# A change to a kernel

A Trainium2 kernel in raw Bass. Each change is traced through the code before it is run; then its result is given, and at the end why.

## The inputs

From the reference program:

~~~python
D_MODEL = 1024
BATCH = 1
SEQ = 2048
DEPTH = 2
CHUNK = 64
N_A_LAYERS = DEPTH // 2
N_B_LAYERS = DEPTH - N_A_LAYERS
RET_HEADS = 4
RET_QK_DIM = D_MODEL // RET_HEADS
RET_V_DIM = 2 * RET_QK_DIM
RET_WIDTH = RET_HEADS * RET_V_DIM
SWA_HEADS = 16
SWA_KV_HEADS = 2
SWA_GROUP = SWA_HEADS // SWA_KV_HEADS
SWA_HEAD_DIM = 64
SWA_WIDTH = SWA_HEADS * SWA_HEAD_DIM
WINDOW = 128
WINDOW_CHUNKS = WINDOW // CHUNK
ROPE_THETA = 10000.0
EPS = 1e-6
NEG_INF = -1e30
kernel_name = "yoco_retention_swa_sink_hybrid"
_drawn_inputs = setup_inputs
def setup_inputs(seed: int = 0) -> dict:
    key = jax.random.key(seed)
    ks = jax.random.split(key, 12)
    f32 = jnp.float32
    x = jax.random.normal(ks[0], (BATCH, SEQ, D_MODEL), f32)
    ret_norm = 1.0 + 0.02 * jax.random.normal(ks[1], (N_A_LAYERS, D_MODEL), f32)
    ret_w_in = jax.random.normal(ks[2], (N_A_LAYERS, D_MODEL, 2 * D_MODEL + 2 * RET_WIDTH), f32) * D_MODEL ** -0.5
    ret_w_out = jax.random.normal(ks[3], (N_A_LAYERS, RET_WIDTH, D_MODEL), f32) * RET_WIDTH ** -0.5
    kv_norm = 1.0 + 0.02 * jax.random.normal(ks[4], (D_MODEL,), f32)
    w_kv = jax.random.normal(ks[5], (D_MODEL, 2 * SWA_KV_HEADS * SWA_HEAD_DIM), f32) * D_MODEL ** -0.5
    swa_norm = 1.0 + 0.02 * jax.random.normal(ks[6], (N_B_LAYERS, D_MODEL), f32)
    swa_w_in = jax.random.normal(ks[7], (N_B_LAYERS, D_MODEL, 2 * SWA_WIDTH), f32) * D_MODEL ** -0.5
    swa_sinks = 2.0 + jax.random.normal(ks[8], (N_B_LAYERS, SWA_HEADS), f32)
    swa_w_out = jax.random.normal(ks[9], (N_B_LAYERS, SWA_WIDTH, D_MODEL), f32) * SWA_WIDTH ** -0.5
    final_norm = 1.0 + 0.02 * jax.random.normal(ks[10], (D_MODEL,), f32)
    return {"x": x, "ret_norm": ret_norm, "ret_w_in": ret_w_in, "ret_w_out": ret_w_out,
            "kv_norm": kv_norm, "w_kv": w_kv, "swa_norm": swa_norm, "swa_w_in": swa_w_in,
            "swa_sinks": swa_sinks, "swa_w_out": swa_w_out, "final_norm": final_norm}
def setup_inputs(seed=0):
    import zlib
    import numpy as np
    out = dict(_drawn_inputs(seed))
    spreads = {}
    factors = {'kv_norm': 8.0, 'swa_norm': 8.0, 'swa_sinks': 8.0, 'final_norm': 2.923}
    for name, (base, spread) in spreads.items():
        noise = np.random.default_rng([zlib.crc32(name.encode()), seed]).standard_normal(out[name].shape)
        drawn = base * np.exp(spread * noise) if base else spread * noise
        out[name] = __import__('jax').numpy.asarray(drawn.astype(out[name].dtype))
    for name, factor in factors.items():
        out[name] = (out[name] * factor).astype(out[name].dtype)
    return out
~~~

## The kernel

This version passes the check below. Parts that the changes do not touch are left out, as marked.

~~~python
from contextlib import ExitStack
import numpy as np
import concourse.bass as bass
from concourse import mybir
F32 = mybir.dt.float32
F32R = mybir.dt.float32r
I32 = mybir.dt.int32
ALU = mybir.AluOpType
ACT = mybir.ActivationFunctionType
AX_X = mybir.AxisListType.X
P = 128
SEQ, D = 2048, 1024
BT = 512
BLOCKS = SEQ // BT
TT = BT // P
KT = D // P
HEADS, DK, DV = 4, 256, 512
RC = 256
SH, SKV, SD = 16, 2, 64
CH = 64
NCH = BT // CH
EPS = 1e-6
RSQRT_STEPS = 15
NEG = -1e30
# ... lines 25 to 31 stand in the diff
        self.unit, self.credit = unit, credit
        self.total = HEADS * head + post
class Place:
    def __init__(self, section, b=0, h=None):
        self.section, self.b, self.h = section, b, h
    def __call__(self, c, n):
# ... lines 38 to 40 left out
        if self.section == "post":
            base += HEADS * c.head
        assert base > 0
        value = self.b * (c.total * c.unit) + base * c.unit
# ... lines 45 to 51 stand in the diff
        def count(name, **kw):
            return Count(ctx.enter_context(nc.semaphore(name)), **kw)
        ps = ctx.enter_context(nc.psum_tensor("ps", [P, 8, 512], F32))
        raw = [sb(f"raw{i}", [P, CHUNK]) for i in range(2)]
        whi = [sb(f"whi{i}", [P, CHUNK], F32R) for i in range(2)]
        wlo = [sb(f"wlo{i}", [P, CHUNK], F32R) for i in range(2)]
        hres = sb("hres", [P, TT, D])
        xhi = sb("xhi", [P, KT, BT], F32R)
        xlo = sb("xlo", [P, KT, BT], F32R)
# ... lines 61 to 65 left out
        cosa = sb("cosa", [P, 2, BT])
# ... lines 67 to 69 left out
        gain = sb("gain", [P, 3, KT])
# ... lines 71 to 96 left out
        fr = sb("fr", [P, 12288], F32R)
        qhl = [fr[:, i * 1024:(i + 1) * 1024].rearrange("p (d t) -> p d t", d=2) for i in range(2)]
        khl = [fr[:, 2048 + i * 1024:2048 + (i + 1) * 1024].rearrange("p (d t) -> p d t", d=2) for i in range(2)]
        shl = [fr[:, 2048 + i * 1024:2048 + (i + 1) * 1024].rearrange("p (c k q) -> p c k q", c=2, k=2) for i in range(2)]
        kthl = [fr[:, 4096 + i * 1024:4096 + (i + 1) * 1024].rearrange("p (t d) -> p t d", t=TT) for i in range(2)]
# ... lines 102 to 109 stand in the diff
        sinp = ff[:, 1024:2048].rearrange("p (d t) -> p d t", d=2)
        on = ff[:, 0:2048].rearrange("p (t e) -> p t e", t=TT)
        sg = ff[:, 2048:4096].rearrange("p (t e) -> p t e", t=TT)
        krot = ff[:, 4096:5120].rearrange("p (d t) -> p d t", d=2)
        smask = ff[:, 5120:6144].rearrange("p (c k) -> p c k", c=2)
# ... lines 115 to 126 stand in the diff
        squares = ff[:, 0:4096].rearrange("p (t d) -> p t d", t=TT)
# ... lines 128 to 133 stand in the diff
        ropes_loaded = count("ropes_loaded", post=2, unit=16, credit=2)
# ... lines 135 to 139 left out
        sq_added = count("x_squares_added", post=7, credit=7)
# ... lines 141 to 147 left out
        x_hi = count("x_hi", post=16, credit=8)
        x_lo = count("x_lo", post=16, credit=8)
# ... lines 150 to 156 stand in the diff
        rrow_done = count("inverse_rms_row_stored", post=1)
# ... lines 158 to 174 left out
        a_new = count("state_new", head=2, credit=1)
        r_hi = count("r_hi", head=2)
        r_lo = count("r_lo", head=2)
# ... lines 178 to 195 left out
        kv_mm = count("kv_tile", post=3)
# ... lines 197 to 206 left out
        q2_parts = count("q_rope_products", post=16)
# ... lines 208 to 214 stand in the diff
        qk_masked = count("qk_masked", post=2)
# ... lines 216 to 223 left out
        p_tr = count("probabilities_transposed", post=16)
# ... lines 225 to 231 stand in the diff
        h2_add = count("h_added_window", post=8, credit=5)
# ... lines 233 to 235 left out
        INITS, CONSTS = 7, 5
        passed = ctx.enter_context(nc.semaphore("waits_passed"))
        block = ctx.enter_context(nc.Block())
        def chunk_view(c, kt):
            return [w[c % 2][:, :].rearrange("p (k n) -> p k n", k=kt) for w in (whi, wlo)]
        @block.sync
        def _(sp):
            for dst, src in ((idt[:, :], ident), (tri[:, :], mask), (rcol[:, :], ret_cols),
                             (gain[:, :, :], gains), (sink[:, :, :], sinks)):
                sp.dma_start(dst, src).then_inc(consts.sem, 16)
            def load_chunk(at, c, src, width=CHUNK):
                sp.wait_ge(w_split.sem, at(w_split, c - 1))
                sp.dma_start(raw[c % 2][:, 0:width], src).then_inc(w_loaded[c % 2].sem, 16)
            sp.wait_ge(inits.sem, INITS)
            with sp.Fori(0, BLOCKS) as b:
                with sp.Fori(0, HEADS) as h:
                    at = Place("head", b, h)
                    for c in range(HEAD_CHUNKS):
# ... lines 254 to 264 stand in the diff
            pool.memset(kwin[:, :, :, :], 0.0).then_inc(inits.sem, 1)
# ... lines 266 to 269 left out
            for n, c in enumerate(credited):
# ... lines 271 to 282 stand in the diff
            def x_root(at):
# ... lines 284 to 286 left out
            with pool.Fori(0, BLOCKS) as b:
                with pool.Fori(0, HEADS) as h:
                    at = Place("head", b, h)
                    for c in range(HEAD_CHUNKS):
                        split_chunk(at, c)
                        if c == 5:
                            pool.wait_ge(o_var.sem, at(o_var, 1))
# ... lines 294 to 300 stand in the diff
            def three(dst, lhs, rhs, start, stop):
                pe.matmul(dst, lhs[0], rhs[0], start=start, stop=False)
                pe.matmul(dst, lhs[0], rhs[1], start=False, stop=False)
                return pe.matmul(dst, lhs[1], rhs[0], start=False, stop=stop)
            def over_tokens(t, bank, c, width, xs, first_kt, kts, start, stop):
                w = chunk_view(c, kts)
                for k in range(kts):
# ... lines 308 to 319 stand in the diff
                pe.wait_ge(sq_added.sem, at(sq_added, 7))
                for t in range(TT):
                    mm = pe.matmul(ps[:, 0, t:t + 1], sqacc[:, t * P:(t + 1) * P], ones[:, 0:1], start=True, stop=True)
# ... lines 323 to 328 left out
            pe.wait_ge(consts.sem, 16 * CONSTS)
# ... lines 330 to 332 left out
            with pe.Fori(0, BLOCKS) as b:
                with pe.Fori(0, HEADS) as h:
# ... lines 335 to 426 left out
                    for n in range(2):
                        pe.wait_ge(w_split.sem, at(w_split, 7 + n))
                        w = chunk_view(6 + n, 4)
                        for t in range(TT):
# ... lines 431 to 434 left out
                            mm.then_inc(out_mm.sem if t < 3 else w_used.sem, 1)
# ... lines 436 to 439 left out
                for k in range(KT):
                    if k == 4:
                        pe.wait_ge(h_add.sem, at(h_add, 0))
# ... lines 443 to 465 stand in the diff
                        mm.then_inc(w_used.sem, 1)
                def transpose_q(i, t):
                    pe.wait_ge(q2_rot.sem, at(q2_rot, 2 * (4 * i + t + 1)))
                    for f in range(4):
                        tr = pe.transpose(ps[:, (4 if i == 0 else 0) + t, f * P:(f + 1) * P],
                                          qrot[:, f * P:(f + 1) * P], idt[:, :])
                    tr.then_inc(q2_tr.sem, 1)
                pe.wait_ge(w_split.sem, at(w_split, Q0 + 1))
# ... lines 474 to 484 left out
                pe.wait_ge(w_split.sem, at(w_split, Q0 + 2))
# ... lines 486 to 488 left out
                query_tile(0, 1, 2)
# ... lines 490 to 507 stand in the diff
                    i, n = divmod(s, NCH)
                    if n == 0:
# ... lines 510 to 517 stand in the diff
                                       qt[:, i, n, 2 * r:2 * r + 2, :].rearrange("p f c -> p (f c)"),
                                       kwin[:, :, n // 2:n // 2 + step + 1:step, :], start=True, stop=True)
                    mm.then_inc(qk.sem, 1)
# ... lines 521 to 536 left out
                def window_out(n, half, t):
# ... lines 538 to 541 left out
                    if t == 3:
                        mm.then_inc(w_used.sem, 1)
                    elif half == 1:
                        mm.then_inc(o2_mm.sem, 1)
                def filler(s):
# ... lines 547 to 552 stand in the diff
                        if s == 2:
                            pe.wait_ge(w_split.sem, at(w_split, Q1 + 2))
# ... lines 555 to 567 stand in the diff
                        scores(s)
# ... lines 569 to 573 left out
                pe.wait_ge(w_split.sem, at(w_split, O0 + 2))
                pe.wait_ge(e_done.sem, at(e_done, 16))
                pe.wait_ge(y2.sem, at(y2, 32))
# ... lines 577 to 589 left out
        def _(act):
# ... lines 591 to 595 left out
            def load_xt(i, blk):
                act.dma_start(xt[:, 4 * i:4 * i + 4, :],
                              x_t[bass.ds(blk * P, P), i * 4 * BT:(i + 1) * 4 * BT].rearrange("p (k t) -> p k t", k=4)
                              ).then_inc(xt_loaded[i].sem, 16)
            def load_ropes(blk):
                act.dma_start(cosa[:, :, :], rope_a[bass.ds(blk * P, P), :].rearrange("p (a t) -> p a t", a=2)).then_inc(ropes_loaded.sem, 16)
                act.dma_start(cosb[:, :, :], rope_b[bass.ds(blk * P, P), :].rearrange("p (a t) -> p a t", a=2)).then_inc(ropes_loaded.sem, 16)
# ... lines 603 to 614 stand in the diff
                    act.wait_ge(xn_done.sem, at(xn_done, k + 1))
                    act.activation(xhi[:, k, :], xt[:, k, :], ACT.Copy, scale=gain[:, 0, k:k + 1]).then_inc(x_hi.sem, 1)
            load_xt(0, 0)
# ... lines 618 to 620 left out
            act.wait_ge(consts.sem, 16 * CONSTS)
# ... lines 622 to 624 left out
            with act.Fori(0, BLOCKS) as b:
                with act.Fori(0, HEADS) as h:
# ... lines 627 to 640 stand in the diff
                    act.wait_ge(s_mm.sem, at(s_mm, 2))
                    for c in range(2):
                        act.wait_ge(s_masked.sem, at(s_masked, c + 1))
                        act.activation(shl[0][:, c].rearrange("p k q -> p (k q)"), smask[:, c, :], ACT.Copy).then_inc(s_hi.sem, 1)
                    for t in range(TT):
                        if t < 3:
                            act.wait_ge(v_mm.sem, at(v_mm, t + 1))
                        else:
                            act.wait_ge(w_used.sem, at(w_used, 4))
                        act.sem_inc(passed, 1)
                        act.activation(vhl[0][:, t, :], ps[:, t, :], ACT.Copy, scale=col(t)).then_inc(v_hi.sem, 1)
# ... lines 652 to 663 left out
                    for t in range(TT):
                        if t < 3:
                            act.wait_ge(g_mm.sem, at(g_mm, t + 1))
                        else:
                            act.wait_ge(w_used.sem, at(w_used, 6))
# ... lines 669 to 671 left out
                    yt_to_hi(3)
# ... lines 673 to 680 stand in the diff
                act.wait_ge(v_carry.sem, at(v_carry, 1))
                for t in range(TT):
                    act.activation(vwin[:, 0, 1, t, :], ps[:, t, P:2 * P], ACT.Copy, scale=rstd[:, t:t + 1]).then_inc(v2_hi.sem, 1)
                act.wait_ge(k_tr.sem, at(k_tr, 1))
                act.wait_ge(k_carry.sem, at(k_carry, 1))
                for g in range(SKV):
                    rows = slice(g * SD, (g + 1) * SD)
                    for odd in range(2):
                        act.activation(kwin[rows, g, 6 * odd:6 * odd + 4, :],
                                       ps[rows, 0, :].rearrange("p (t o c) -> p t o c", t=TT, o=2)[:, :, odd, :],
                                       ACT.Copy).then_inc(k_win.sem, 1)
                act.wait_ge(rrow_mm.sem, at(rrow_mm, 1))
                act.activation(rrow, ps[:, 1, :], ACT.Copy).then_inc(rrow_done.sem, 1)
                def store_q(i, t):
                    act.wait_ge(q2_tr.sem, at(q2_tr, 4 * i + t + 1))
# ... lines 696 to 708 stand in the diff
                    if s >= 1 and s < 17:
# ... lines 710 to 712 left out
                        act.activation(pthl[0][:, (s - 1) % 2, :], ps[:, 6, :], ACT.Copy).then_inc(pt_hi.sem, 1)
                    if s < 16:
# ... lines 715 to 720 left out
                        act.wait_ge(sd_done.sem, at(sd_done, s + 1))
# ... lines 722 to 742 stand in the diff
                act.dma_start(fn[:, :], fnorm.partition_broadcast(P)).then_inc(fn_loaded.sem, 16)
                square_sums(at, 4)
                for t in range(TT):
                    act.wait_ge(fin.sem, at(fin, t + 1))
                    act.dma_start(out[bass.ds(b * BT + t * P, P), :], hres[:, t, :]).then_inc(out_stored.sem, 16)
# ... lines 748 to 753 left out
        def _(dve):
            def less_hi(dst, src, hi, c):
                return dve.tensor_tensor(dst, src, hi.bitcast(F32), ALU.subtract).then_inc(c.sem, 1)
            def scaled_less_hi(dst, src, scale, hi, c):
                return dve.scalar_tensor_tensor(dst, src, scale, hi.bitcast(F32), ALU.mult, ALU.subtract).then_inc(c.sem, 1)
            def inverse_root(at, n, squares):
# ... lines 760 to 767 left out
                for i in range(3):
                    src, dst = nwb, rstd if i == 2 else nwb
# ... lines 770 to 809 left out
            with dve.Fori(0, BLOCKS) as b:
                with dve.Fori(0, HEADS) as h:
                    at = Place("head", b, h)
# ... lines 813 to 820 stand in the diff
                        dve.tensor_tensor(sinp, ps[:, 2 * n:2 * n + 2, :], cosa[:, 1:2, :].broadcast_to(both), ALU.mult).then_inc(rope_mul.sem, 1)
                        dve.wait_ge(rope_mul.sem, at(rope_mul, 2 * n + 2))
                        dve.tensor_tensor(dst[:, 0, :], rot[:, 0, :], sinp[:, 1, :], ALU.subtract).then_inc(rope_rot.sem, 1)
                        dve.tensor_tensor(dst[:, 1, :], rot[:, 1, :], sinp[:, 0, :], ALU.add).then_inc(rope_rot.sem, 1)
                    dve.wait_ge(ropes_loaded.sem, at(ropes_loaded, 0))
                    dve.wait_ge(w_used.sem, at(w_used, 1))
# ... lines 827 to 831 left out
                    dve.wait_ge(w_used.sem, at(w_used, 2))
                    rope(1, krot)
# ... lines 834 to 839 stand in the diff
                    for c in range(2):
                        dve.wait_ge(s_mm.sem, at(s_mm, c + 1))
                        dve.tensor_tensor(smask[:, c, :], ps[:, 4 + c, :], tri[:, :], ALU.mult).then_inc(s_masked.sem, 1)
# ... lines 843 to 909 left out
# ... lines 910 to 923 stand in the diff
                                      ps[:, 0:4, 0:P].rearrange("p t (g c) -> p t g c", g=4),
                                      cosb[:, a, :].rearrange("p (t c) -> p t c", t=TT).unsqueeze(2).broadcast_to([P, TT, 4, 32]),
                                      ALU.mult).then_inc(k_parts.sem, 1)
# ... lines 927 to 929 left out
                dve.tensor_tensor(r[:, :, 0, :], r[:, :, 0, :], q[:, :, 1, :], ALU.subtract).then_inc(k_rot.sem, 1)
# ... lines 931 to 937 left out
                def rope_q(i, t):
                    m = 4 * i + t
# ... lines 940 to 946 stand in the diff
# ... lines 947 to 949 left out
                    else:
                        dve.wait_ge(q2_rot.sem, at(q2_rot, 2 * m))
                    src = ps[:, (4 if i == 0 else 0) + t, :].rearrange("p (g c) -> p g c", c=32)
                    r, q = qrot, qsin
                    for dst, a in ((r, 0), (q, 1)):
                        dve.tensor_tensor(dst.rearrange("p (g c) -> p g c", c=32), src,
                                          cosb[:, a, t * 32:(t + 1) * 32].unsqueeze(1).broadcast_to([P, 16, 32]),
                                          ALU.mult).then_inc(q2_parts.sem, 1)
                    dve.wait_ge(q2_parts.sem, at(q2_parts, 2 * m + 2))
                    r, q = halves(r, 8), halves(q, 8)
# ... lines 960 to 974 stand in the diff
                    src = ps[:, 4 + s % 2, :].rearrange("p (j k) -> p j k", j=4)
                    dve.wait_ge(qk.sem, at(qk, s + 1))
                    if n == 0:
                        dve.wait_ge(nprev_set.sem, at(nprev_set, 0))
                        dve.tensor_scalar(src[:, :, CH:2 * CH], src[:, :, CH:2 * CH], nprev[:, 0:1], None, ALU.add).then_inc(qk_masked.sem, 1)
# ... lines 980 to 983 left out
                    dve.tensor_reduce(mx[:, :], src, AX_X, ALU.max).then_inc(mx_done.sem, 1)
# ... lines 985 to 989 left out
                def probabilities(s):
# ... lines 991 to 997 left out
                    dve.tensor_tensor(probs[:, s % 2], probs[:, s % 2], rinv[:, :].unsqueeze(2).broadcast_to([P, 4, P]), ALU.mult).then_inc(p_done.sem, 1)
                def gate(s):
                    i, n = divmod(s, NCH)
# ... lines 1001 to 1009 stand in the diff
                for s in range(18):
                    if s < 16:
                        row_max(s)
                    if 1 <= s < 17:
                        dve.wait_ge(pt_hi.sem, at(pt_hi, s))
                        less_hi(pthl[1][:, (s - 1) % 2, :], ps[:, 6, :], pthl[0][:, (s - 1) % 2, :], pt_lo)
# ... lines 1016 to 1030 stand in the diff
                def add_to_h2(n, t):
                    if t < 3:
                        dve.wait_ge(o2_mm.sem, at(o2_mm, 3 * n + t + 1))
                    else:
                        dve.wait_ge(w_used.sem, at(w_used, O0 + 3 + n))
# ... lines 1036 to 1056 left out
def tables():
# ... lines 1058 to 1063 left out
    rope_a = cs.reshape(P, 2, BLOCKS, BT).transpose(2, 0, 1, 3).reshape(BLOCKS * P, 2 * BT)
    cs = np.stack(rope(SD), axis=0)
    rope_b = cs.reshape(2, BLOCKS, TT, P, 32).transpose(1, 3, 0, 2, 4).reshape(BLOCKS * P, 2 * TT * 32)
    j, k, i = np.arange(P)[:, None, None], np.arange(2)[None, :, None], np.arange(RC)[None, None, :]
    mask = (k * P + j <= i).astype(np.float32).reshape(P, 2 * RC)
    cols = np.zeros((P, HEADS, 16))
    for h in range(HEADS):
        g = 1.0 - 2.0 ** (-5.0 - h)
        for t in range(TT):
            row = (t % 2) * P + np.arange(P)
# ... lines 1074 to 1078 left out
def lay_out(inputs):
# ... lines 1080 to 1082 left out
    qh, vh = slice(0, 4), slice(4, 8)
    chunks = []
    for h in range(HEADS):
        chunks += [a[:, :, h * DK:(h + 1) * DK], a[:, :, D + h * DK:D + (h + 1) * DK]]
        for base in (2 * D, 2 * D + HEADS * DV):
            chunks += [a[:, s, base + h * DV:base + (h + 1) * DV] for s in (qh, vh)]
        chunks += [o[:, 4 * h:4 * h + 4, n * 512:(n + 1) * 512] for n in range(2)]
    swa = inputs["swa_w_in"][0].reshape(D, 2, SKV, SH // SKV, SD).transpose(0, 1, 3, 2, 4).reshape(D, 2 * D)
# ... lines 1091 to 1110 stand in the diff
    from concourse.bass_utils import run_bass_kernel_spmd as run
    nc = bacc.Bacc("TRN2", target_bir_lowering=False, num_devices=1, dynamic_dma_scratch_size=1024)
    given = {k: np.asarray(v) for k, v in inputs.items()}
# ... lines 1114 to 1117 left out
    build(nc, out=res, **aps)
    r = run(nc, [{f"in_{k}": v for k, v in arrays.items()}], core_ids=[0])
    return r.results[0]["out_0"].reshape(1, SEQ, D)
~~~

## The check

Each version is built for the chip and then run in the instruction-level simulator with its race detector on. The run must end, and the outputs must be finite and agree with the reference within bounds. A version can fail by a data race, a semaphore race, a deadlock, NaN or inf, wrong values, a read of memory that it has not written, or a refusal by the build. The simulator fills memory that was never written with NaN and refuses most reads of bytes that still belong to an earlier tile.

## Change 1, to the kernel above

~~~diff
--- before.py
+++ after.py
@@ -25,7 +25,9 @@
 CHUNK = 2048
 HEAD_CHUNKS = 8
 POST_CHUNKS = 14
-KV_A, KV_B, Q0, G0, Q1, O0 = 0, 1, 2, 4, 8, 10
+KV, Q0, Q1, O0 = 0, 1, 5, 10
+GATE_CHUNK = [3, 3, 4, 4, 7, 7, 8, 9]
+HALF_CHUNKS = (8, 9)
 class Count:
     def __init__(self, sem, head=0, post=0, unit=1, credit=0):
         self.sem, self.head, self.post = sem, head, post
@@ -45,7 +47,7 @@
         if self.section == "head" and c.head:
             value = value + self.h * (c.head * c.unit)
         return value
-def build(nc, x, x_t, stream, kv_stream, rope_a, rope_b, mask, ident, ret_cols, gains, sinks, fnorm, out):
+def build(nc, x, x_t, stream, rope_a, rope_b, mask, ident, ret_cols, gains, sinks, fnorm, out):
     with ExitStack() as ctx:
         def sb(name, shape, dt=F32):
             return ctx.enter_context(nc.sbuf_tensor(name, shape, dt))
@@ -102,8 +104,7 @@
         vhl = [fr[:, 6144 + i * 2048:6144 + (i + 1) * 2048].rearrange("p (t e) -> p t e", t=TT) for i in range(2)]
         ythl = [fr[:, 6144 + i * 2048:6144 + (i + 1) * 2048].rearrange("p (e t) -> p e t", e=4) for i in range(2)]
         rhl = [fr[:, 10240 + i * 1024:10240 + (i + 1) * 1024].rearrange("p (d e) -> p d e", d=2) for i in range(2)]
-        kvx = [fr[:, i * 4096:(i + 1) * 4096].rearrange("p (k t) -> p k t", k=KT) for i in range(2)]
-        y2hl = kvx
+        y2hl = [fr[:, i * 4096:(i + 1) * 4096].rearrange("p (k t) -> p k t", k=KT) for i in range(2)]
         pthl = [fr[:, 8192 + i * 1024:8192 + (i + 1) * 1024].rearrange("p (a c) -> p a c", a=2) for i in range(2)]
         ff = sb("ff", [P, 10240])
         rot = ff[:, 0:1024].rearrange("p (d t) -> p d t", d=2)
@@ -115,12 +116,13 @@
         qt = ff[:, 0:4096].rearrange("p (i n f c) -> p i n f c", i=2, n=NCH, f=4)
         sgt = ff[:, 4096:8192].rearrange("p (f t) -> p f t", f=KT)
         probs = ff[:, 8192:9216].rearrange("p (a j k) -> p a j k", a=2, j=4)
-        rrow = ff[:, 8192:8704]
+        rrow = cosa[:, 0, :]
         rdiag = ff[:, 8704:9216].rearrange("p (t k) -> p t k", t=TT)
         qrot = ff[:, 9216:9728]
         qsin = ff[:, 9728:10240]
         fn = ff[:, 9216:10240]
         xt = ff[:, 0:4096].rearrange("p (k t) -> p k t", k=KT)
+        held = ff[:, 0:2048].rearrange("p (f t) -> p f t", f=4)
         sqacc = ff[:, 8192:8704]
         xrow = sqacc
         sqtmp = ff[:, 9216:10240].rearrange("p (a t) -> p a t", a=2)
@@ -128,6 +130,7 @@
         consts = count("consts_loaded")
         inits = count("memory_initialised")
         w_loaded = [count(f"w_loaded{i}", head=4, post=7, unit=16) for i in range(2)]
+        w_scaled = count("w_scaled", post=10)
         w_hi = count("w_hi", head=8, post=14)
         w_split = count("w_split", head=8, post=14, credit=2)
         w_used = count("w_used", head=8, post=14, credit=2)
@@ -150,7 +153,6 @@
         sq_sum = count("sq_sum", post=8)
         rsqrt_step = count("rsqrt_step", post=2 * RSQRT_STEPS)
         ht_done = count("h_transposed", post=8)
-        kvx_lo = count("kvx_lo", post=8)
         cosb_scaled = count("cosb_scaled", post=1)
         rdiag_done = count("inverse_rms_spread", post=1)
         rrow_mm = count("inverse_rms_row", post=1)
@@ -208,7 +210,7 @@
         q2_rot = count("q_rotated", post=16)
         q2_tr = count("q_transposed", post=8)
         q2_out = count("q_stored", post=8)
-        g2_mm = count("gate_tile", post=4)
+        g2_mm = count("gate_tile", post=3)
         g2_scaled = count("gate_scaled", post=8)
         g2_silu = count("gate_silu", post=8)
         qk = count("qk", post=16)
@@ -225,7 +227,8 @@
         pt_hi = count("pt_hi", post=16)
         pt_lo = count("pt_lo", post=16)
         pv = count("pv", post=16)
-        y2 = count("gated", post=32)
+        y2 = count("pv_read", post=32)
+        y2_gated = count("held_gated", post=4)
         y2_hi = count("y2_hi", post=8)
         y2_lo = count("y2_lo", post=8)
         o2_mm = count("window_out_tile", post=6)
@@ -254,11 +257,13 @@
                         load_chunk(at, c, stream[bass.ds(h * (HEAD_CHUNKS * P) + c * P, P), :])
                 at = Place("post", b)
                 for c in range(POST_CHUNKS):
-                    if c < 2:
-                        load_chunk(at, c, kv_stream[c * P:(c + 1) * P, :], CHUNK // 2)
+                    row = HEADS * HEAD_CHUNKS + c - (c > HALF_CHUNKS[0])
+                    src = stream[row * P:(row + 1) * P, :]
+                    if c in HALF_CHUNKS:
+                        half = c - HALF_CHUNKS[0]
+                        load_chunk(at, c, src[:, half * CHUNK // 2:(half + 1) * CHUNK // 2], CHUNK // 2)
                     else:
-                        first = (HEADS * HEAD_CHUNKS + c - 2) * P
-                        load_chunk(at, c, stream[first:first + P, :])
+                        load_chunk(at, c, src)
         @block.gpsimd
         def _(pool):
             pool.memset(state[:, :], 0.0).then_inc(inits.sem, 1)
@@ -271,12 +276,28 @@
                 pool.memset(junk[:, n:n + 1], 0.0).then_inc(c.sem, c.credit * c.unit)
             pool.memset(junk[:, len(credited):len(credited) + 1], 0.0).then_inc(inits.sem, 1)
             pool.wait_ge(inits.sem, INITS)
+            pool.wait_ge(consts.sem, 16 * CONSTS)
             def split_chunk(at, c, width=CHUNK):
                 pool.wait_ge(w_loaded[c % 2].sem, at(w_loaded[c % 2], c // 2 + 1))
                 pool.wait_ge(w_used.sem, at(w_used, c - 1))
                 pool.sem_inc(passed, 1)
                 src = raw[c % 2][:, 0:width]
                 hi, lo = whi[c % 2][:, 0:width], wlo[c % 2][:, 0:width]
+                pool.tensor_scalar(hi, src, 1.0, 1.0, ALU.mult, ALU.mult).then_inc(w_hi.sem, 1)
+                pool.wait_ge(w_hi.sem, at(w_hi, c + 1))
+                pool.tensor_tensor(lo, src, hi.bitcast(F32), ALU.subtract).then_inc(w_split.sem, 1)
+            def split_chunk_with_gain(at, c, norm, first_kt, kts, width=CHUNK):
+                pool.wait_ge(w_loaded[c % 2].sem, at(w_loaded[c % 2], c // 2 + 1))
+                pool.wait_ge(w_used.sem, at(w_used, c - 1))
+                pool.sem_inc(passed, 1)
+                src = raw[c % 2][:, 0:width]
+                hi, lo = whi[c % 2][:, 0:width], wlo[c % 2][:, 0:width]
+                tiles = src.rearrange("p (k n) -> p k n", k=kts)
+                for k in range(kts):
+                    ins = pool.tensor_scalar(tiles[:, k, :], tiles[:, k, :], gain[:, norm, first_kt + k:first_kt + k + 1], 1.0, ALU.mult, ALU.mult)
+                ins.then_inc(w_scaled.sem, 1)
+                pool.wait_ge(w_scaled.sem, at(w_scaled, c + 1))
+                pool.sem_inc(passed, 1)
                 pool.tensor_scalar(hi, src, 1.0, 1.0, ALU.mult, ALU.mult).then_inc(w_hi.sem, 1)
                 pool.wait_ge(w_hi.sem, at(w_hi, c + 1))
                 pool.tensor_tensor(lo, src, hi.bitcast(F32), ALU.subtract).then_inc(w_split.sem, 1)
@@ -294,7 +315,12 @@
                             pool.tensor_tensor(ors[:, :], ov2[:, :], mhalf[:, :], ALU.pow).then_inc(o_rstd.sem, 1)
                 at = Place("post", b)
                 for c in range(POST_CHUNKS):
-                    split_chunk(at, c, CHUNK // 2 if c < 2 else CHUNK)
+                    if c >= O0:
+                        split_chunk(at, c)
+                    elif c in (Q0, Q0 + 1, Q1, Q1 + 1):
+                        split_chunk_with_gain(at, c, 2, 4 * ((c - Q0) % 2), 4)
+                    else:
+                        split_chunk_with_gain(at, c, 1 if c == KV else 2, 0, KT, CHUNK // 2 if c in HALF_CHUNKS else CHUNK)
                 x_root(at)
         @block.tensor
         def _(pe):
@@ -308,12 +334,6 @@
                     tok = slice(t * P, (t + 1) * P)
                     mm = three(ps[:, bank, 0:width], [v[:, first_kt + k, tok] for v in xs],
                                [v[:, k, 0:width] for v in w], start and k == 0, stop and k == kts - 1)
-                return mm
-            def over_features(f, bank, c, xs):
-                w = [v[c % 2][:, :].rearrange("p (k n) -> p k n", k=KT) for v in (whi, wlo)]
-                for k in range(KT):
-                    mm = three(ps[:, bank, :], [v[:, k, f * P:(f + 1) * P] for v in w],
-                               [v[:, k, :] for v in xs], k == 0, k == KT - 1)
                 return mm
             xs = [xhi, xlo]
             def next_square_sums(at):
@@ -443,23 +463,18 @@
                     for t in range(TT):
                         tr = pe.transpose(ps[:, k, t * P:(t + 1) * P], hres[:, t, k * P:(k + 1) * P], idt[:, :])
                     tr.then_inc(ht_done.sem, 1)
-                pe.wait_ge(kvx_lo.sem, at(kvx_lo, 4))
-                pe.wait_ge(x_lo.sem, at(x_lo, 4))
-                for c in (KV_A, KV_B):
-                    pe.wait_ge(w_split.sem, at(w_split, c + 1))
-                    if c == KV_B:
-                        pe.wait_ge(kvx_lo.sem, at(kvx_lo, 8))
-                        pe.wait_ge(x_lo.sem, at(x_lo, 8))
-                    w = [v[c % 2][:, 0:CHUNK // 2].rearrange("p (k n) -> p k n", k=4) for v in (whi, wlo)]
+                pe.wait_ge(w_split.sem, at(w_split, KV + 1))
+                w = chunk_view(KV, KT)
+                for k in range(KT):
+                    if k in (0, 4, 5, 6, 7):
+                        pe.wait_ge(x_lo.sem, at(x_lo, max(k + 1, 4)))
                     for t in range(TT):
-                        for k in range(4):
-                            mm = three(ps[:, t, 0:256], [v[:, 4 * c + k, t * P:(t + 1) * P] for v in kvx],
-                                       [v[:, k, :] for v in w], c == 0 and k == 0, c == 1 and k == 3)
-                        if c == 1 and t < 3:
-                            mm.then_inc(kv_mm.sem, 1)
-                    mm.then_inc(w_used.sem, 1)
+                        mm = three(ps[:, t, 0:256], [v[:, k, t * P:(t + 1) * P] for v in xs],
+                                   [v[:, k, :] for v in w], k == 0, k == KT - 1)
+                        if k == KT - 1:
+                            mm.then_inc(kv_mm.sem if t < 3 else w_used.sem, 1)
                 def query_tile(i, half, t):
-                    mm = over_tokens(t, (4 if i == 0 else 0) + t, half, BT, xs, 4 * half, 4, half == 0, half == 1)
+                    mm = over_tokens(t, (4 if i == 0 else 0) + t, Q0 + half, BT, xs, 4 * half, 4, half == 0, half == 1)
                     if half == 1 and t < 3:
                         mm.then_inc(q2_mm.sem, 1)
                     elif t == 3:
@@ -490,18 +505,25 @@
                 transpose_q(0, 1)
                 query_tile(0, 1, 3)
                 transpose_q(0, 2)
-                for f in range(KT):
-                    c = G0 + f // 2
-                    if f % 2 == 0:
+                def gate_half(f, half):
+                    c = GATE_CHUNK[f]
+                    if half == 0 and GATE_CHUNK[f - 1] != c:
                         pe.wait_ge(w_split.sem, at(w_split, c + 1))
+                    width = CHUNK // 2 if c in HALF_CHUNKS else CHUNK
+                    w = [v[c % 2][:, 0:width].rearrange("p (k n) -> p k n", k=KT) for v in (whi, wlo)]
+                    col = 0 if c in HALF_CHUNKS else (f % 2) * P
+                    for k in range(4 * half, 4 * half + 4):
+                        mm = three(ps[:, f % 4, :], [v[:, k, col:col + P] for v in w],
+                                   [v[:, k, :] for v in xs], k == 0, k == KT - 1)
+                    if half == 1:
+                        mm.then_inc(g2_mm.sem if f in (0, 2, 4) else w_used.sem, 1)
+                for f in range(4):
                     if f == 0:
                         pe.wait_ge(k_win.sem, at(k_win, 4))
                     if f == 1:
                         pe.wait_ge(rrow_done.sem, at(rrow_done, 1))
-                    if f >= 4:
-                        pe.wait_ge(g2_scaled.sem, at(g2_scaled, f - 3))
-                    mm = over_features(f % 2, f % 4, c, xs)
-                    mm.then_inc(g2_mm.sem if f % 2 == 0 else w_used.sem, 1)
+                    gate_half(f, 0)
+                    gate_half(f, 1)
                     if f == 0:
                         transpose_q(0, 3)
                 def scores(s):
@@ -510,8 +532,6 @@
                         pe.wait_ge(q2_out.sem, at(q2_out, 4 * (i + 1)))
                     if s >= 2:
                         pe.wait_ge(e_done.sem, at(e_done, s - 1))
-                    elif s == 0:
-                        pe.wait_ge(g2_scaled.sem, at(g2_scaled, 8))
                     step = 6 if n % 2 else 5
                     for r in range(2):
                         mm = pe.matmul(ps[:, 4 + s % 2, r * 256:(r + 1) * 256],
@@ -547,6 +567,7 @@
                     if s == 0:
                         pe.wait_ge(w_split.sem, at(w_split, Q1 + 1))
                     if s < 2:
+                        pe.wait_ge(g2_scaled.sem, at(g2_scaled, 2 * s + 2))
                         query_tile(1, 0, 2 * s)
                         query_tile(1, 0, 2 * s + 1)
                     elif s < 6:
@@ -555,13 +576,18 @@
                         query_tile(1, 1, s - 2)
                         if s >= 3:
                             transpose_q(1, s - 3)
-                    elif s == 6:
-                        transpose_q(1, 3)
-                    elif s >= 14:
+                    elif s < 14:
+                        f, half = divmod(s - 6 + 8, 2)
+                        if s == 6:
+                            transpose_q(1, 3)
+                        if half == 0:
+                            pe.wait_ge(q2_out.sem, at(q2_out, f + 1))
+                        gate_half(f, half)
+                    else:
                         if s == 14:
                             pe.wait_ge(w_split.sem, at(w_split, O0 + 1))
                             pe.wait_ge(y2_lo.sem, at(y2_lo, 4))
-                            pe.wait_ge(q2_out.sem, at(q2_out, 8))
+                        pe.wait_ge(g2_scaled.sem, at(g2_scaled, s - 14 + 5))
                         window_out(0, 0, s - 14)
                 for s in range(16 + 2):
                     if s < 16:
@@ -603,12 +629,13 @@
             def load_x(blk):
                 act.dma_start(hres[:, :, :], x[bass.ds(blk * BT, BT), :].rearrange("(t p) d -> p t d", p=P)).then_inc(x_loaded.sem, 16)
             def next_squares(at):
-                for k in range(KT):
+                for n in range(KT):
+                    k = (n + 4) % KT
                     if k % 4 == 0:
                         act.wait_ge(xt_loaded[k // 4].sem, at(xt_loaded[k // 4], 1))
-                    if k >= 3:
-                        act.wait_ge(sq_added.sem, at(sq_added, k - 2))
-                    dst = sqacc if k == 0 else sqtmp[:, k % 2, :]
+                    if n >= 3:
+                        act.wait_ge(sq_added.sem, at(sq_added, n - 2))
+                    dst = sqacc if n == 0 else sqtmp[:, n % 2, :]
                     act.activation(dst, xt[:, k, :], ACT.Square).then_inc(sq_done.sem, 1)
             def next_hi(at, first):
                 for k in range(KT):
@@ -627,14 +654,14 @@
                     at = Place("head", b, h)
                     col = lambda n: rcol[:, bass.ds(h * 16 + n, 1)]
                     st = state[:, bass.ds(h * (2 * DV), 2 * DV)]
-                    act.wait_ge(a_new.sem, at(a_new, 0))
                     act.wait_ge(o_mm.sem, at(o_mm, 0))
-                    act.sem_inc(passed, 1)
-                    act.activation(rhl[0].rearrange("p d e -> p (d e)"), st, ACT.Copy, scale=col(12)).then_inc(r_hi.sem, 1)
                     act.wait_ge(rope_rot.sem, at(rope_rot, 2))
                     act.activation(qhl[0], rot, ACT.Copy).then_inc(q_hi.sem, 1)
                     act.wait_ge(rope_rot.sem, at(rope_rot, 4))
                     act.activation(khl[0], krot, ACT.Copy).then_inc(k_hi.sem, 1)
+                    act.wait_ge(a_new.sem, at(a_new, 0))
+                    act.sem_inc(passed, 1)
+                    act.activation(rhl[0].rearrange("p d e -> p (d e)"), st, ACT.Copy, scale=col(12)).then_inc(r_hi.sem, 1)
                     act.wait_ge(kt_mm.sem, at(kt_mm, 1))
                     act.activation(kthl[0].rearrange("p t d -> p (t d)"), ps[:, 6:8, :].rearrange("p a c -> p (a c)"),
                                    ACT.Copy).then_inc(kt_hi.sem, 1)
@@ -673,8 +700,7 @@
                 at = Place("post", b)
                 for k in range(KT):
                     act.wait_ge(ht_done.sem, at(ht_done, k + 1))
-                    act.activation(kvx[0][:, k, :], ps[:, k, :], ACT.Copy, scale=gain[:, 1, k:k + 1])
-                    act.activation(xhi[:, k, :], ps[:, k, :], ACT.Copy, scale=gain[:, 2, k:k + 1]).then_inc(x_hi.sem, 1)
+                    act.activation(xhi[:, k, :], ps[:, k, :], ACT.Copy).then_inc(x_hi.sem, 1)
                 square_sums(at, 0)
                 act.activation(kwin[:, :, 5, :], kwin[:, :, 9, :], ACT.Copy).then_inc(k_carry.sem, 1)
                 act.wait_ge(k_parts.sem, at(k_parts, 2))
@@ -696,13 +722,13 @@
                     act.activation(qt[:, i, 2 * t:2 * t + 2, :, :],
                                    ps[:, (4 if i == 0 else 0) + t, :].rearrange("p (f n c) -> p n f c", f=4, n=2),
                                    ACT.Copy, scale=SD ** -0.5).then_inc(q2_out.sem, 1)
-                for t in range(3):
-                    store_q(0, t)
-                for f in range(KT):
+                def gate_silu(f):
                     act.wait_ge(g2_scaled.sem, at(g2_scaled, f + 1))
                     act.activation(sgt[:, f, :], sgt[:, f, :], ACT.Silu).then_inc(g2_silu.sem, 1)
-                    if f == 0:
-                        store_q(0, 3)
+                for t in range(TT):
+                    store_q(0, t)
+                for f in range(4):
+                    gate_silu(f)
                 def split_y(f):
                     act.activation(y2hl[0][:, f, :], sgt[:, f, :], ACT.Copy).then_inc(y2_hi.sem, 1)
                 for s in range(18):
@@ -722,21 +748,22 @@
                         act.activation(esk[:, s % 2, :], sd[:, s % 2, :], ACT.Exp).then_inc(e_done.sem, 1)
                     if 4 <= s < 8:
                         store_q(1, s - 4)
+                    if s == 16:
+                        for f in range(4, 8):
+                            gate_silu(f)
                     if 10 <= s < 14:
                         if s == 10:
                             act.wait_ge(y2.sem, at(y2, 16))
                         split_y(s - 10)
-                    if s == 9:
-                        act.wait_ge(qk.sem, at(qk, 8))
-                        load_xt(0, b + 1)
                     if s == 16:
                         act.wait_ge(qk.sem, at(qk, 16))
                         load_xt(1, b + 1)
-                        act.wait_ge(q2_rot.sem, at(q2_rot, 16))
+                        act.wait_ge(g2_scaled.sem, at(g2_scaled, 8))
                         load_ropes(b + 1)
-                act.wait_ge(y2.sem, at(y2, 32))
                 for f in range(4, 8):
+                    act.wait_ge(y2_gated.sem, at(y2_gated, f - 3))
                     split_y(f)
+                load_xt(0, b + 1)
                 next_squares(at)
                 next_hi(at, 8)
                 act.wait_ge(sq_added.sem, at(sq_added, 7))
@@ -813,8 +840,6 @@
                     col = lambda n, m=1: rcol[:, bass.ds(h * 16 + n, m)]
                     st = state[:, bass.ds(h * (2 * DV), 2 * DV)]
                     r_flat = [r.rearrange("p d e -> p (d e)") for r in rhl]
-                    dve.wait_ge(r_hi.sem, at(r_hi, 1))
-                    scaled_less_hi(r_flat[1], st, col(12), r_flat[0], r_lo)
                     def rope(n, dst):
                         both = [P, 2, BT]
                         dve.tensor_tensor(rot, ps[:, 2 * n:2 * n + 2, :], cosa[:, 0:1, :].broadcast_to(both), ALU.mult).then_inc(rope_mul.sem, 1)
@@ -834,6 +859,8 @@
                     dve.wait_ge(rope_rot.sem, at(rope_rot, 4))
                     dve.wait_ge(k_hi.sem, at(k_hi, 1))
                     less_hi(khl[1], krot, khl[0], k_lo)
+                    dve.wait_ge(r_hi.sem, at(r_hi, 1))
+                    scaled_less_hi(r_flat[1], st, col(12), r_flat[0], r_lo)
                     dve.wait_ge(kt_hi.sem, at(kt_hi, 1))
                     less_hi(kthl[1].rearrange("p t d -> p (t d)"), ps[:, 6:8, :].rearrange("p a c -> p (a c)"),
                             kthl[0].rearrange("p t d -> p (t d)"), kt_lo)
@@ -910,14 +937,13 @@
                 dve.tensor_copy(vwin[SD:P, :, 0, 0, :], vwin[SD:P, :, 1, 3, :].bitcast(F32)).then_inc(v_carry.sem, 1)
                 for k in range(KT):
                     dve.wait_ge(x_hi.sem, at(x_hi, k + 1))
-                    scaled_less_hi(kvx[1][:, k, :], ps[:, k, :], gain[:, 1, k:k + 1], kvx[0][:, k, :], kvx_lo)
-                    scaled_less_hi(xlo[:, k, :], ps[:, k, :], gain[:, 2, k:k + 1], xhi[:, k, :], x_lo)
+                    less_hi(xlo[:, k, :], ps[:, k, :], xhi[:, k, :], x_lo)
                 inverse_root(at, 0, 4)
                 tab = cosb[:, :, :].rearrange("p a (t c) -> p a t c", t=TT)
                 dve.tensor_tensor(tab, tab, rstd[:, :].unsqueeze(1).unsqueeze(3).broadcast_to([P, 2, TT, 32]),
                                   ALU.mult).then_inc(cosb_scaled.sem, 1)
                 spread(rstd, rdiag_done)
-                dve.wait_ge(w_used.sem, at(w_used, 2))
+                dve.wait_ge(w_used.sem, at(w_used, KV + 1))
                 dve.wait_ge(cosb_scaled.sem, at(cosb_scaled, 1))
                 for dst, a in ((qrot, 0), (qsin, 1)):
                     dve.tensor_tensor(dst.rearrange("p (t g c) -> p t g c", t=TT, g=4),
@@ -940,7 +966,7 @@
                     if t < 3:
                         dve.wait_ge(q2_mm.sem, at(q2_mm, 3 * i + t + 1))
                     else:
-                        dve.wait_ge(w_used.sem, at(w_used, 4 if i == 0 else 10))
+                        dve.wait_ge(w_used.sem, at(w_used, (Q0 if i == 0 else Q1) + 2))
                     if m == 0:
                         dve.wait_ge(k_tr.sem, at(k_tr, 1))
                     if m >= 1:
@@ -960,15 +986,15 @@
                     dve.tensor_tensor(r[:, :, 0, :], r[:, :, 0, :], q[:, :, 1, :], ALU.subtract).then_inc(q2_rot.sem, 1)
                     dve.tensor_tensor(r[:, :, 1, :], r[:, :, 1, :], q[:, :, 0, :], ALU.add).then_inc(q2_rot.sem, 1)
                 def scale_gate(f):
-                    if f % 2 == 0:
+                    if f in (0, 2, 4):
                         dve.wait_ge(g2_mm.sem, at(g2_mm, f // 2 + 1))
                     else:
-                        dve.wait_ge(w_used.sem, at(w_used, G0 + f // 2 + 1))
+                        dve.wait_ge(w_used.sem, at(w_used, GATE_CHUNK[f] + 1))
                     dve.tensor_tensor(sgt[:, f, :], ps[:, f % 4, :], rrow, ALU.mult).then_inc(g2_scaled.sem, 1)
                 for t in range(TT):
                     rope_q(0, t)
                 dve.wait_ge(rrow_done.sem, at(rrow_done, 1))
-                for f in range(KT):
+                for f in range(4):
                     scale_gate(f)
                 def row_max(s):
                     i, n = divmod(s, NCH)
@@ -1001,9 +1027,12 @@
                     dve.wait_ge(pv.sem, at(pv, s + 1))
                     for g in range(SKV):
                         rows = slice(g * SD, (g + 1) * SD)
-                        y = sgt[rows, 4 * i:4 * i + 4, n * CH:(n + 1) * CH].rearrange("p (r f) c -> p r f c", r=2)
                         o = ps[rows, 7, :].rearrange("p (r g f c) -> p r g f c", r=2, g=2, f=2)[:, :, g]
-                        dve.tensor_tensor(y, o, y, ALU.mult).then_inc(y2.sem, 1)
+                        to = (sgt if i == 0 else held)[rows, 0:4, n * CH:(n + 1) * CH].rearrange("p (r f) c -> p r f c", r=2)
+                        if i == 0:
+                            dve.tensor_tensor(to, o, to, ALU.mult).then_inc(y2.sem, 1)
+                        else:
+                            dve.tensor_copy(to, o).then_inc(y2.sem, 1)
                 def split_y(f):
                     dve.wait_ge(y2_hi.sem, at(y2_hi, f + 1))
                     less_hi(y2hl[1][:, f, :], sgt[:, f, :], y2hl[0][:, f, :], y2_lo)
@@ -1016,15 +1045,22 @@
                     if s < 16:
                         probabilities(s)
                     if s >= 2:
+                        if s == 10:
+                            dve.wait_ge(qk.sem, at(qk, 8))
                         gate(s - 2)
                     if 2 <= s < 6:
                         rope_q(1, s - 2)
+                    if s in (8, 10, 12, 14):
+                        scale_gate(s // 2)
                     if 10 <= s < 14:
                         if s == 10:
                             dve.wait_ge(y2.sem, at(y2, 16))
                         split_y(s - 10)
                 dve.memset(nprev[:, :], 0.0).then_inc(nprev_set.sem, 1)
                 dve.wait_ge(y2.sem, at(y2, 32))
+                dve.wait_ge(g2_silu.sem, at(g2_silu, 8))
+                for f in range(4, 8):
+                    dve.tensor_tensor(sgt[:, f, :], held[:, f - 4, :], sgt[:, f, :], ALU.mult).then_inc(y2_gated.sem, 1)
                 for f in range(4, 8):
                     split_y(f)
                 add_next_squares(at)
@@ -1091,20 +1127,20 @@
     b = swa.reshape(KT, P, 2 * D).transpose(1, 0, 2)
     rows = inputs["swa_w_out"][0].reshape(SKV, SH // SKV, SD, D).transpose(1, 0, 2, 3).reshape(D, D)
     w = rows.reshape(KT, P, D).transpose(1, 0, 2)
-    chunks += [b[:, s, 0:512] for s in (qh, vh)]
-    chunks += [b[:, :, D + j * 256:D + (j + 1) * 256] for j in range(4)]
-    chunks += [b[:, s, 512:1024] for s in (qh, vh)]
+    kv = inputs["w_kv"].reshape(KT, P, -1).transpose(1, 0, 2)
+    gate = lambda first, tiles: b[:, :, D + first * P:D + (first + tiles) * P]
+    chunks += [kv] + [b[:, s, 0:512] for s in (qh, vh)] + [gate(0, 2), gate(2, 2)]
+    chunks += [b[:, s, 512:1024] for s in (qh, vh)] + [gate(4, 2)]
+    chunks += [np.stack([gate(6, 1), gate(7, 1)], axis=1)]
     chunks += [w[:, s, n * 512:(n + 1) * 512] for s in (qh, vh) for n in range(2)]
     stream = np.concatenate([c.reshape(P, CHUNK) for c in chunks], axis=0)
-    kv = inputs["w_kv"].reshape(KT, P, -1).transpose(1, 0, 2)
-    kv_stream = np.concatenate([kv[:, s].reshape(P, CHUNK // 2) for s in (qh, vh)], axis=0)
     gains = np.stack([v.reshape(KT, P).T for v in (inputs["ret_norm"][0], inputs["kv_norm"], inputs["swa_norm"][0])], axis=1)
     s = inputs["swa_sinks"][0].reshape(SKV, 2, 2, 2).transpose(3, 1, 2, 0).reshape(2, 1, 8)
     sinks = np.broadcast_to(s, (2, CH, 8)).reshape(P, 2, 4)
     x = inputs["x"][0]
     x_t = x.reshape(BLOCKS, BT, KT, P).transpose(0, 3, 2, 1).reshape(BLOCKS * P, KT * BT)
     x_t = np.concatenate([x_t, x_t[-P:]], axis=0)
-    return {"x": np.concatenate([x, x[-BT:]], axis=0), "x_t": x_t, "stream": stream, "kv_stream": kv_stream, "gains": gains, "sinks": sinks,
+    return {"x": np.concatenate([x, x[-BT:]], axis=0), "x_t": x_t, "stream": stream, "gains": gains, "sinks": sinks,
             "fnorm": inputs["final_norm"]}
 def kernel(**inputs):
     import concourse.bacc as bacc
~~~

### Trace

1. Hunks in order.
   - Constants: KV=0, Q0=1, Q1=5, O0=10, a gate map, two half chunks.
   - `kvx` goes; `y2hl` keeps fr 0:8192.
   - `rrow` moves to `cosa[:, 0, :]`; new `held` at ff 0:2048.
   - Semaphores: `w_scaled` (post=10) and `y2_gated` (4) new, `kvx_lo` gone, `g2_mm` 4→3.
   - sync: new chunk rows. pool: in-place gain scaling of `raw`.
   - PE: KV loop with k outer; gates 4..7 moved into fillers; waits moved.
   - ACT: `next_squares` order rotated, `r_hi` after `k_hi`, silus 4..7 at s=16, `load_xt(0)` late.
   - DVE: `r_lo` later, second half copied to `held`, gating after the loop.
   - Host: new stream layout.

2. Do the stream rows match? Heads take 32. The host appends kv (32), Q0 (33, 34), gate pairs (35, 36), Q1 (37, 38), gate 4-5 (39), the stack of 6 and 7 (40), out (41..44). `row = 32 + c - (c > 8)` gives c=0→32, c=7→39, c=8 and 9→40, c=10→41, c=13→44. The stack is [P, 2, 8, 128], so columns 0:1024 are gate 6 and 1024:2048 gate 7. kv is 8*256 = 2048 wide. These agree.

3. Gain scaling. Chunks 1, 2, 5, 6 get `4 * ((c - Q0) % 2)` = 0, 4, 0, 4. KV takes norm 1, the rest norm 2, all with eight k-tiles. `gain[:, norm, k:k+1]` is a [P,1] SBUF scalar, legal on GpSimd, and pool now waits for all constants, whose DMAs sync issues before its own first wait. Only the last of the scaling instructions increments `w_scaled`: could `hi` read an unfinished tile? Each Q7 core works on its own partitions and takes its next instruction after finishing its share, as the Trainium skill's GPSIMD page states; the tiles and the later read keep the same partitions, and the wait `at(w_scaled, c + 1)` stands between. Ten scaled chunks, ten increments. The next DMA into `raw` waits on `w_split(c - 1)`, after both readers.

4. `w_used` counts. KV: t=3, k=7 gives 1. Q0 halves at t=3 give 2, 3. Gates f=1, 3 give 4, 5. Q1 gives 6, 7. Gates f=5, 6, 7 give 8, 9, 10. Out gives 14. `scale_gate` waits `GATE_CHUNK[f] + 1` = 4, 5, 8, 9, 10 for the same f; `g2_mm` at f=0, 2, 4 gives 1, 2, 3. Pool's chunk 7 needs use 6, which is chunk 5 in `query_tile(1, 0, 3)` at s=1, before PE needs chunk 7 at s=6; chunk 9 needs chunk 7 used at s=9, and is read at s=12. No cycle. Buffer parity: Q0+half = 1, 2 and Q1+half = 5, 6 both give 1, 0.

5. KV matmuls into banks 0..3 while transposed h is still being read? At k=0 PE waits `x_lo` 4, and each `x_lo` follows `x_hi` of the same k, so both readers have left banks 0..3. Later k=4..7 wait 5..8. The four groups lie in different banks, so `start` at k=0 clears only its own bank, as the skill's PSUM page describes the zero region. At k=7 `x_lo` is 8, which also frees banks 4..7 for `query_tile(0, ...)`.

6. Gate and query banks 0..3.
   - f=0 waits `k_win` 4, ahead of which ACT issued the v reads; f=1 waits `rrow_done`.
   - `query_tile(1, 0, 2s)` now waits `g2_scaled` 2 at s=0, 4 at s=1, covering the two banks each trip writes.
   - Fillers: `divmod(s + 2, 2)` gives (4,0) at s=6, (5,1) at s=9, (7,1) at s=13. Half 0 waits `q2_out` f+1: f=4 waits 5, so tile (1,0) in bank 0 has been stored; f=7 waits 8.
   - `scale_gate` 4..7 runs at DVE s=8, 10, 12, 14, after PE fillers 7, 9, 11, 13.
   - `window_out` at s=14..17 waits `g2_scaled` 5..8, freeing banks in order.
   
   Scores lost the `g2_scaled` 8 wait: it guarded banks 0..3, while scores use 4 and 5, covered by `q2_out` 4. `probs` no longer shares bytes with `rrow`.

7. Does `rrow` in `cosa` live long enough? Its last reader is `scale_gate(7)`. `load_ropes` waits `g2_scaled` 8 before reloading. That replaced `q2_rot` 16: DVE issued `rope_q(1, 3)` at s=5, long before, and consumed `q2_parts`, so `cosb` is free too. ACT's write of `rrow` follows `rrow_mm`, itself behind DVE's `spread`, after all head ropes.

8. `held` over qt half 0. The first write is `gate(8)` at s=10, behind `qk` 8, the last score reading i=0. After the loop DVE waits `y2` 32 and `g2_silu` 8, then multiplies `held` into sgt 4..7. ACT's `load_xt(0)` over ff 0:2048 follows `y2_gated` 4. `next_squares` starts at k=4, waiting on xt half 1 first, at n=4 on half 0; `sq_added` n-2 still guards the two `sqtmp` slots. sgt half 0 needs its silu before `gate(0)`: ACT issues silus 0..3 before the loop, and `pv` depends on later ACT work through `pt_hi`. `next_hi` overwriting `xhi` is behind `g2_scaled` 8, hence behind PE's last gate.

9. Wait cycles near the end: ACT silus at s=16 need DVE s=14, which needs scores 14 and `pv` 13, not ACT s=16. DVE's `y2_hi` wait follows its own four `y2_gated`. ACT's `store_q(0, 3)` before the silus needs PE gate 0, which needs only `k_win`, set earlier.

10. Head reorder. Without the early `r_hi` wait, may DVE's `rot` write at ff 0:1024 race? After a block, the printed last ACT writer there is `square_sums`; the `fin` stores come after DVE's normalisation, whose printed root helper takes those sums. Between heads the `on` readers are mostly in left-out lines; rope also waits `w_used` 1. ACT's qhl write keeps `o_mm` 0 and gains `rope_rot` 2. State update follows `r_lo`, which waits `r_hi`. Whether PE waits `r_lo` before its k projection is left out; nothing printed requires it.

11. Forecast: the tables, counts and banks agree. The riskiest new access is `held` over query storage and the next xt load, closed by `qk` 8 and by `y2_gated` 4 before `load_xt(0, b + 1)`. A residue stays in the unprinted head code of step 10. The version is expected to pass.

Verdict before the run: it passes the check (chance of passing: 82 in 100).

### Result

The version passed the check.

## Why change 1 passed

A near version failed with a data race:

~~~text
RaceCondition: Single-core race (core 0)
READ(ff) without proper synchronization with prior op WRITE(ff) which is DVE instruction #387, but this READ is only synchronized with DVE instructions through #386.
Prior Instruction I-3911 : DVE TensorTensor wait:S[denominator_inverse]>=R[DVE_tmp_3461] out=[dt.float32@ff_set+8192:[[10240, 128], [1, 512]]] in=[dt.float32@ff_set+8192:[[10240, 128], [1, 512]], dt.float32@rinv_set:[[4, 128], [1, 4], [0, 128]]] op=AluOpType.mult  update:S[probabilities]++1
[cut]
~~~

From that version to this one:

~~~diff
--- before.py
+++ after.py
@@ -117,5 +117,5 @@
         sgt = ff[:, 4096:8192].rearrange("p (f t) -> p f t", f=KT)
         probs = ff[:, 8192:9216].rearrange("p (a j k) -> p a j k", a=2, j=4)
-        rrow = ff[:, 8192:8704]
+        rrow = cosa[:, 0, :]
         rdiag = ff[:, 8704:9216].rearrange("p (t k) -> p t k", t=TT)
         qrot = ff[:, 9216:9728]
@@ -759,5 +759,5 @@
                         act.wait_ge(qk.sem, at(qk, 16))
                         load_xt(1, b + 1)
-                        act.wait_ge(q2_rot.sem, at(q2_rot, 16))
+                        act.wait_ge(g2_scaled.sem, at(g2_scaled, 8))
                         load_ropes(b + 1)
                 for f in range(4, 8):
~~~

The easiest place to break is the inverse-RMS row. Gates 4..7 are now scaled inside the window loop: `if s in (8, 10, 12, 14): scale_gate(s // 2)` reads `rrow` after `probabilities(s)` in the same trip. Those trips are even, so `probs[:, s % 2]` is slot 0, ff 8192:8704, exactly the old `rrow = ff[:, 8192:8704]`.

The near version kept that alias. Its message names the in-place DVE multiply at `ff_set+8192`, 512 wide, that updates `probabilities`; a later `READ(ff)` is ordered only through #386, the write being #387. The reader is not named; likely it is `scale_gate` reading `rrow`. A wait would not have helped: the row was already overwritten.

Before change 1 all eight `scale_gate` calls stood ahead of the loop, so the row was dead when `probs` was first written.

`rrow = cosa[:, 0, :]` separates the bytes. The next rope load then has to come after the row's last reader, the eighth scaling at s=14: at s=16 ACT waits `g2_scaled` 8 already in `gate_silu(7)`, and again in `act.wait_ge(g2_scaled.sem, at(g2_scaled, 8))`, both ahead of `load_ropes`. Dropping that wait alone is not run. The rule, from code and message: an alias must not be rewritten before its last reader.

On a chip. No chip run of this version is shown, and a pass in the simulator leaves that open.

The trace in hindsight. The forecast was right. Step 7 decided it, with step 6's "`probs` no longer shares bytes with `rrow`": last reader `scale_gate(7)`, reload held by `g2_scaled` 8. The near run confirms that hazard; the last step nevertheless ranked `held` as riskiest.

Step 9 is false in "needs PE gate 0, which needs only `k_win`": `GATE_CHUNK[-1]` is 9, not 3, so `gate_half(0, 0)` also waits `w_split` at 4, and `transpose_q(0, 3)` waits `q2_rot` 8. Pool's chunk 3 needs `w_used` 2, given by `query_tile(0, 0, 3)`, so there is still no cycle.

Step 10 is false in "gains `rope_rot` 2": that wait already stood before the qhl write and is an unchanged line of the diff; what the write loses is the `a_new` wait, which now comes after it. Step 10 otherwise rested on left-out head lines; the pass settles its doubt for the checker only.

To carry over. When a change moves readers of an aliased scratch row into a later loop, list every write to those bytes in that loop by slot, and after relocating the row check that the next load of its new home waits for the last reader.
